# Reordering the pool-queue weight-sum pipeline: load, adds and store of the two alternating staging tiles

A Trainium2 kernel in Tile, reviewed for correctness before it was run.

## The reference

~~~python
import jax, jax.numpy as jnp
from jax import lax
import numpy as np
D_MODEL = 1024
BATCH = 1
SEQ = 1024
DEPTH = 1
DEC_BATCH = 1
DEC_SEQ = 32
PAST_LEN = 512
CHUNK = 64
WINDOW = 128
WIN_CHUNKS = WINDOW // CHUNK
HEAD_DIM = 64
N_HEADS = D_MODEL // HEAD_DIM
N_KV_HEADS = 4
GROUP = N_HEADS // N_KV_HEADS
Q_DIM = N_HEADS * HEAD_DIM
KV_DIM = N_KV_HEADS * HEAD_DIM
CONV_DIM = D_MODEL
CONV_WIDTH = 3
N_MEM = 256
MEM_HEADS = 4
MEM_HEAD_DIM = 64
MEM_DIM = MEM_HEADS * MEM_HEAD_DIM
D_FF = 4 * D_MODEL
EPS = 1e-6
ATTN_SCALE = HEAD_DIM ** -0.5
MEM_SCALE = MEM_HEAD_DIM ** -0.5
IN_COLS = Q_DIM + 2 * KV_DIM + 3 * CONV_DIM + 2 * D_MODEL
SPLITS = (Q_DIM, Q_DIM + KV_DIM, Q_DIM + 2 * KV_DIM, Q_DIM + 2 * KV_DIM + CONV_DIM,
          Q_DIM + 2 * KV_DIM + 2 * CONV_DIM, Q_DIM + 2 * KV_DIM + 3 * CONV_DIM,
          Q_DIM + 2 * KV_DIM + 3 * CONV_DIM + D_MODEL)
kernel_name = 'hybrid_chunk_stream_swa_sink_shortconv_step'
def rms_norm(x, g):
    xf = x.astype(jnp.float32)
    y = xf * lax.rsqrt(jnp.mean(xf * xf, axis=-1, keepdims=True) + EPS)
    return (y * g.astype(jnp.float32)).astype(x.dtype)
def alibi_slopes():
    return jnp.exp2(-8.0 * jnp.arange(1, N_HEADS + 1, dtype=jnp.float32) / N_HEADS)
def sink_softmax(s, sink):
    m = jnp.maximum(jnp.max(s, axis=-1, keepdims=True), sink)
    p = jnp.exp(s - m)
    return p / (jnp.sum(p, axis=-1, keepdims=True) + jnp.exp(sink - m))
def window_attn_prompt(q, k, v, sink):
    B, S = q.shape[0], q.shape[1]
    nb = S // CHUNK
    J = (WIN_CHUNKS + 1) * CHUNK
    pad = ((0, 0), (WIN_CHUNKS * CHUNK, 0), (0, 0), (0, 0))
    kp = jnp.pad(k, pad).reshape(B, nb + WIN_CHUNKS, CHUNK, N_KV_HEADS, HEAD_DIM)
    vp = jnp.pad(v, pad).reshape(B, nb + WIN_CHUNKS, CHUNK, N_KV_HEADS, HEAD_DIM)
    kb = jnp.concatenate([kp[:, j:j + nb] for j in range(WIN_CHUNKS + 1)], axis=2)
    vb = jnp.concatenate([vp[:, j:j + nb] for j in range(WIN_CHUNKS + 1)], axis=2)
    qb = q.reshape(B, nb, CHUNK, N_KV_HEADS, GROUP, HEAD_DIM)
    s = jnp.einsum('bnqkgd,bnjkd->bnkgqj', qb, kb, preferred_element_type=jnp.float32) * ATTN_SCALE
    qpos = jnp.arange(S, dtype=jnp.int32).reshape(nb, CHUNK)
    kpos = (jnp.arange(nb, dtype=jnp.int32)[:, None] - WIN_CHUNKS) * CHUNK + jnp.arange(J, dtype=jnp.int32)[None, :]
    dist = jnp.abs(qpos[:, :, None] - kpos[:, None, :]).astype(jnp.float32)
    slopes = alibi_slopes().reshape(N_KV_HEADS, GROUP)
    bias = -slopes[None, None, :, :, None, None] * dist[None, :, None, None, :, :]
    valid = (kpos >= 0)[None, :, None, None, None, :]
    s = jnp.where(valid, s + bias, jnp.finfo(jnp.float32).min)
    sk = sink.astype(jnp.float32).reshape(N_KV_HEADS, GROUP)[None, None, :, :, None, None]
    p = sink_softmax(s, sk)
    o = jnp.einsum('bnkgqj,bnjkd->bnqkgd', p.astype(v.dtype), vb)
    return o.reshape(B, S, Q_DIM)
def window_attn_sample(q, k_new, v_new, k_cache, v_cache, sink):
    Bd, n = q.shape[0], q.shape[1]
    rows = k_cache.shape[1]
    kk = jnp.concatenate([k_cache, k_new], axis=1)
    vv = jnp.concatenate([v_cache, v_new], axis=1)
    qg = q.reshape(Bd, n, N_KV_HEADS, GROUP, HEAD_DIM)
    s = jnp.einsum('bqkgd,bjkd->bkgqj', qg, kk, preferred_element_type=jnp.float32) * ATTN_SCALE
    qpos = PAST_LEN + jnp.arange(n, dtype=jnp.int32)
    kpos = PAST_LEN - rows + jnp.arange(rows + n, dtype=jnp.int32)
    dist = jnp.abs(qpos[:, None] - kpos[None, :]).astype(jnp.float32)
    slopes = alibi_slopes().reshape(N_KV_HEADS, GROUP)
    s = s - slopes[None, :, :, None, None] * dist[None, None, None]
    sk = sink.astype(jnp.float32).reshape(N_KV_HEADS, GROUP)[None, :, :, None, None]
    p = sink_softmax(s, sk)
    o = jnp.einsum('bkgqj,bjkd->bqkgd', p.astype(vv.dtype), vv)
    return o.reshape(Bd, n, Q_DIM)
def memory_kv(mem, g_mem, w_ckv):
    kv = rms_norm(mem, g_mem) @ w_ckv
    mk, mv = jnp.split(kv, 2, axis=-1)
    B = mem.shape[0]
    return (mk.reshape(B, N_MEM, MEM_HEADS, MEM_HEAD_DIM), mv.reshape(B, N_MEM, MEM_HEADS, MEM_HEAD_DIM))
def trunk_layer(x, attn_core, conv_left, mem_k, mem_v, g_mix, w_in, conv_w, w_attn_out, w_conv_out,
                w_mix_out, g_cross, w_cq, w_co, g_mlp, w_up, w_down):
    B, n = x.shape[0], x.shape[1]
    h = rms_norm(x, g_mix)
    z = h @ w_in
    q, k, v, ch, cb, cc, ga, gb = jnp.split(z, SPLITS, axis=-1)
    q = q.reshape(B, n, N_HEADS, HEAD_DIM)
    k = k.reshape(B, n, N_KV_HEADS, HEAD_DIM)
    v = v.reshape(B, n, N_KV_HEADS, HEAD_DIM)
    a = attn_core(q, k, v) @ w_attn_out
    u = cc * ch
    up = jnp.concatenate([conv_left, u], axis=1)
    conv = up[:, 0:n] * conv_w[0]
    for j in range(1, CONV_WIDTH):
        conv = conv + up[:, j:j + n] * conv_w[j]
    bo = (cb * conv) @ w_conv_out
    x = x + (jax.nn.sigmoid(ga) * a + jax.nn.sigmoid(gb) * bo) @ w_mix_out
    hc = rms_norm(x, g_cross)
    cq = (hc @ w_cq).reshape(B, n, MEM_HEADS, MEM_HEAD_DIM)
    s = jnp.einsum('bqhd,bmhd->bhqm', cq, mem_k, preferred_element_type=jnp.float32) * MEM_SCALE
    p = jax.nn.softmax(s, axis=-1)
    co = jnp.einsum('bhqm,bmhd->bqhd', p.astype(mem_v.dtype), mem_v).reshape(B, n, MEM_DIM)
    x = x + co @ w_co
    hm = rms_norm(x, g_mlp)
    x = x + jnp.square(jax.nn.relu(hm @ w_up)) @ w_down
    return x, k, v, up[:, -(CONV_WIDTH - 1):]
def setup_inputs(seed: int = 0) -> dict:
    key = jax.random.key(seed)
    ks = jax.random.split(key, 24)
    f32 = jnp.float32
    win_rows = min(WINDOW, PAST_LEN)
    def nrm(k, shape, scale):
        return jax.random.normal(k, shape, f32) * scale
    def gain(k, shape):
        return 1.0 + 0.05 * jax.random.normal(k, shape, f32)
    return {
        'x_prompt': nrm(ks[0], (BATCH, SEQ, D_MODEL), 1.0),
        'x_sample': nrm(ks[1], (DEC_BATCH, DEC_SEQ, D_MODEL), 1.0),
        'mem_prompt': nrm(ks[2], (BATCH, N_MEM, D_MODEL), 1.0),
        'cache_attn_k': nrm(ks[3], (DEPTH, DEC_BATCH, win_rows, N_KV_HEADS, HEAD_DIM), 1.0),
        'cache_attn_v': nrm(ks[4], (DEPTH, DEC_BATCH, win_rows, N_KV_HEADS, HEAD_DIM), 1.0),
        'state_conv': nrm(ks[5], (DEPTH, DEC_BATCH, CONV_WIDTH - 1, CONV_DIM), 1.0),
        'cache_mem_k': nrm(ks[6], (DEPTH, DEC_BATCH, N_MEM, MEM_HEADS, MEM_HEAD_DIM), 1.0),
        'cache_mem_v': nrm(ks[7], (DEPTH, DEC_BATCH, N_MEM, MEM_HEADS, MEM_HEAD_DIM), 1.0),
        'norm_mix_g': gain(ks[8], (DEPTH, D_MODEL)),
        'w_in': nrm(ks[9], (DEPTH, D_MODEL, IN_COLS), D_MODEL ** -0.5),
        'conv_w': nrm(ks[10], (DEPTH, CONV_WIDTH, CONV_DIM), CONV_WIDTH ** -0.5),
        'attn_sink': nrm(ks[11], (DEPTH, N_HEADS), 0.5),
        'w_attn_out': nrm(ks[12], (DEPTH, Q_DIM, D_MODEL), Q_DIM ** -0.5),
        'w_conv_out': nrm(ks[13], (DEPTH, CONV_DIM, D_MODEL), CONV_DIM ** -0.5),
        'w_mix_out': nrm(ks[14], (DEPTH, D_MODEL, D_MODEL), D_MODEL ** -0.5),
        'norm_cross_g': gain(ks[15], (DEPTH, D_MODEL)),
        'norm_mem_g': gain(ks[16], (DEPTH, D_MODEL)),
        'w_cq': nrm(ks[17], (DEPTH, D_MODEL, MEM_DIM), D_MODEL ** -0.5),
        'w_ckv': nrm(ks[18], (DEPTH, D_MODEL, 2 * MEM_DIM), D_MODEL ** -0.5),
        'w_co': nrm(ks[19], (DEPTH, MEM_DIM, D_MODEL), MEM_DIM ** -0.5),
        'norm_mlp_g': gain(ks[20], (DEPTH, D_MODEL)),
        'w_up': nrm(ks[21], (DEPTH, D_MODEL, D_FF), D_MODEL ** -0.5),
        'w_down': nrm(ks[22], (DEPTH, D_FF, D_MODEL), 0.5 * D_FF ** -0.5),
        'norm_final_g': gain(ks[23], (D_MODEL,)),
    }
def reference(x_prompt, x_sample, mem_prompt, cache_attn_k, cache_attn_v, state_conv, cache_mem_k, cache_mem_v,
              norm_mix_g, w_in, conv_w, attn_sink, w_attn_out, w_conv_out, w_mix_out, norm_cross_g, norm_mem_g,
              w_cq, w_ckv, w_co, norm_mlp_g, w_up, w_down, norm_final_g):
    xp = x_prompt
    xs = x_sample
    prompt_rows = min(WINDOW, xp.shape[1])
    kp_l, vp_l, cp_l, mkp_l, mvp_l = [], [], [], [], []
    ks_l, vs_l, cs_l = [], [], []
    for l in range(DEPTH):
        sink = attn_sink[l]
        shared = (norm_mix_g[l], w_in[l], conv_w[l], w_attn_out[l], w_conv_out[l], w_mix_out[l],
                  norm_cross_g[l], w_cq[l], w_co[l], norm_mlp_g[l], w_up[l], w_down[l])
        mk, mv = memory_kv(mem_prompt, norm_mem_g[l], w_ckv[l])
        zero_left = jnp.zeros((xp.shape[0], CONV_WIDTH - 1, CONV_DIM), xp.dtype)
        xp, kp, vp, cpst = trunk_layer(xp, lambda q, k, v: window_attn_prompt(q, k, v, sink),
                                       zero_left, mk, mv, *shared)
        kp_l.append(kp[:, -prompt_rows:])
        vp_l.append(vp[:, -prompt_rows:])
        cp_l.append(cpst)
        mkp_l.append(mk)
        mvp_l.append(mv)
        kc, vc = cache_attn_k[l], cache_attn_v[l]
        xs, kn, vn, csst = trunk_layer(xs, lambda q, k, v: window_attn_sample(q, k, v, kc, vc, sink),
                                       state_conv[l], cache_mem_k[l], cache_mem_v[l], *shared)
        ks_l.append(kn)
        vs_l.append(vn)
        cs_l.append(csst)
    y_prompt = rms_norm(xp, norm_final_g)
    y_sample = rms_norm(xs, norm_final_g)
    return (y_prompt, y_sample,
            jnp.stack(kp_l), jnp.stack(vp_l), jnp.stack(cp_l), jnp.stack(mkp_l), jnp.stack(mvp_l),
            jnp.stack(ks_l), jnp.stack(vs_l), jnp.stack(cs_l))
_drawn_inputs = setup_inputs
def setup_inputs(seed=0):
    import zlib
    import numpy as np
    out = dict(_drawn_inputs(seed))
    spreads = {}
    factors = {'attn_sink': 6.201, 'norm_cross_g': 8.0}
    for name, (base, spread) in spreads.items():
        noise = np.random.default_rng([zlib.crc32(name.encode()), seed]).standard_normal(out[name].shape)
        drawn = base * np.exp(spread * noise) if base else spread * noise
        out[name] = __import__('jax').numpy.asarray(drawn.astype(out[name].dtype))
    for name, factor in factors.items():
        out[name] = (out[name] * factor).astype(out[name].dtype)
    return out
~~~

## The kernel before

This version passed the check below.

Parts that the change does not touch are left out, as marked.

~~~python
from contextlib import ExitStack
import numpy as np
import concourse.bass as bass
import concourse.tile as tile
from concourse import mybir
from concourse._compat import with_exitstack
from concourse.masks import make_identity
F32 = mybir.dt.float32
F32R = mybir.dt.float32r
AF = mybir.ActivationFunctionType
ALU = mybir.AluOpType
AX = mybir.AxisListType
PSUM = bass.MemoryType.PSUM
DRAM = bass.MemoryType.DRAM
P = 128
D = 1024
NT = 1056
NPR = 1024
CH = [(0, 384), (384, 384), (768, 288)]
NF = 8
HT = 528
QT = 264
KV = 4
EPS = 1e-6
NCT = 6
G_MIX, G_CROSS, G_MEM, G_MLP, G_FIN = 0, 8, 16, 24, 32
# ... lines 27 to 30 left out
NPARAM = 100
@with_exitstack
def hybrid_step(ctx: ExitStack, tc: tile.TileContext, io):
    nc = tc.nc
    act, dve, pool_e, pe, sp = nc.scalar, nc.vector, nc.gpsimd, nc.tensor, nc.sync
    uid = [0]
    def nm(s):
        uid[0] += 1
        return f"{s}_{uid[0]}"
    def opened(name, **kw):
        cm = tc.tile_pool(name=name, **kw)
# ... lines 42 to 44 left out
    misc = ctx.enter_context(tc.tile_pool(name="misc", bufs=1))
    wp = ctx.enter_context(tc.tile_pool(name="wp", bufs=3))
    tp = ctx.enter_context(tc.tile_pool(name="tp", bufs=1))
    ps_cm, ps = opened("ps", bufs=1, space=PSUM)
    dram = ctx.enter_context(tc.tile_pool(name="dram", bufs=1, space=DRAM))
    ga_pool = ctx.enter_context(tc.tile_pool(name="ga", bufs=3))
    prm = misc.tile([P, NPARAM], F32, name="prm")
    ident = misc.tile([P, P], F32, name="ident")
    ones = misc.tile([P, 1], F32, name="ones")
    ones_r = misc.tile([P, P], F32R, name="ones_r")
    nsink = misc.tile([P, 20], F32, name="nsink")
    def col(j):
        return prm[:, j : j + 1]
    def spill(name):
        return [dram.tile([P, NF, n], F32, name=f"{name}{c}") for c, (_, n) in enumerate(CH)]
    ao_d = [[dram.tile([P, 2, n], F32, name=f"ao_d{c}_{kv}") for kv in range(KV)] for c, (_, n) in enumerate(CH)]
    bc_d, m1_d = spill("bc_d"), spill("m1_d")
    xn_d = dram.tile([P, NF, NT], F32, name="xn_d")
    op_d = {k: dram.tile([P, 16, HT], F32, name=f"{k}_d") for k in ("b11", "b21", "b22", "n1", "n3", "t2", "n4")}
    s1_d = dram.tile([P, 16, HT], F32, name="s1_d")
    wsum_d = dram.tile([4, 2, 4, P, 4, 256], F32, name="wsum_d")
    UP = [(8 * g + i, 8 * g + i + 4) for g in range(4) for i in range(4)]
    usum_d = dram.tile([2, P, 2, 2, 512], F32, name="usum_d")
    gsum_d = dram.tile([7, P, 2, 2, 512], F32, name="gsum_d")
    a_d = spill("a_d")
    xs_d = {k: dram.tile([P, 4, 384], F32, name=f"xs_{k}") for k in ("n3", "b22", "n4")}
    mk_d = dram.tile([2, P, 256], F32, name="mk_d")
    mv_d = dram.tile([2, P, 256], F32, name="mv_d")
    def pin(ins):
        return tc.keep_in_program_order(ins)
    def acc_tile(shape):
        return ps.tile(shape, F32, tag="acc", bufs=n_acc, name=nm("acc"))
    n_acc = 3
    def tmp(n, dt=F32):
        return tp.tile([P, n], dt, tag="ct", bufs=NCT, name=nm("ct"))
    def slot(pool, tag, n, dt=F32R, bufs=None):
        return pool.tile([P, n], dt, tag=tag, bufs=bufs, name=nm(tag))
# ... lines 82 to 85 left out
    LOOK = 2
    STOP = ("stop",)
    ready = []
    wpos = [0]
    def split(hi, lo, src):
        act.copy(hi, src)
        dve.tensor_sub(lo, src, hi.bitcast(F32))
    def weight(key):
        name, *at = key
        if name in ("w_down", "w_sum"):
            q, j, t = at
            return (wsum_d if name == "w_sum" else io[name])[j, t, :, :, q].rearrange("i p c -> p i c")
        if name == "g_sum":
            return gsum_d[at[0]][:, at[1]].rearrange("p h c -> p (h c)")
        src = io[name]
        for j in at:
            src = src[j]
        return src
    fetched = []
    third = {}
    def fetch_w(raw=None):
# ... lines 107 to 112 left out
        elif third and third["n"] % 3 == 0:
            raw = third["pool"].tile([P, 4, 256], F32, tag="ws", name=nm("wr3")).rearrange("p q c -> p (q c)")
        else:
            raw = wp.tile([P, 1024], F32, tag="wr", bufs=2, name=nm("wr"))
        src = weight(worder[wpos[0] + len(fetched)])
        load = sp.dma_start(raw.rearrange("p (i c) -> p i c", i=4) if len(src.shape) == 3 else raw, src)
        if third and third["n"] == 3 and third["pool"] is W["pool"]:
            pin(load)
        fetched.append(raw)
    def issue_w(pieces=(slice(0, 1024),)):
        if not fetched:
            fetch_w()
        raw = fetched.pop(0)
        key = worder[wpos[0]]
        hi = wp.tile([P, 1024], F32R, tag="wh", name=nm("wh"))
        lo = wp.tile([P, 1024], F32R, tag="wl", name=nm("wl"))
# ... lines 129 to 131 left out
        else:
            for at in pieces:
                split(hi[:, at], lo[:, at], raw[:, at])
            if key in kept:
                kept[key] = dram.tile([P, 1024], F32, name=nm("wl_d"))
# ... lines 137 to 139 left out
    def next_w(key):
        while len(ready) <= LOOK and wpos[0] < len(worder) and worder[wpos[0]] is not STOP:
            issue_w()
        k, w = ready.pop(0)
        assert k == key, (k, key)
        return w
# ... lines 146 to 149 left out
    def gemm(out, w, acts):
        wh, wl = w
        for k, (hi, lo) in enumerate(acts):
            a = slice(k * P, k * P + P)
            pe.matmul(out, wh[:, a], hi, start=(k == 0), stop=False)
            pe.matmul(out, wh[:, a], lo, start=False, stop=False)
            pe.matmul(out, wl[:, a], hi, start=False, stop=(k == len(acts) - 1))
    def gemm_tok(a, ws, acts, cols):
        for k in range(NF):
# ... lines 159 to 164 left out
    BLOCKS = [[0, 128, 256], [0, 128, 256], [0, 128, 160]]
    R, RC = [None] * 3, [None] * 3
    accs = [None] * 3
    xacc = [None]
    def xacc_tile():
        xacc[0] = tp.tile([P, 1056], F32, tag="xacc", name=nm("xacc"))
        return xacc[0]
    def stats_col(accs, blocks, rcol):
        nb = len(blocks)
        pq = ps.tile([P, nb], F32, tag="pt", bufs=2, name=nm("pq"))
        for j, b in enumerate(blocks):
            for i, acc in enumerate(accs):
                pe.matmul(pq[:, j : j + 1], acc[:, b : b + P], ones, start=(i == 0), stop=(i == len(accs) - 1))
        v, s, y, t = (misc.tile([P, nb], F32, tag=x, bufs=2, name=nm(x)) for x in ("st_v", "st_s", "st_y", "st_t"))
        dve.tensor_scalar(v, pq, 1.0 / D, EPS, op0=ALU.mult, op1=ALU.add)
        act.activation(s, v, AF.Sqrt)
        dve.reciprocal(y, s)
        dve.tensor_mul(t, v, y)
        dve.scalar_tensor_tensor(t, t, -0.5, y, op0=ALU.mult, op1=ALU.mult)
        dve.scalar_tensor_tensor(rcol, t, 1.5, y, op0=ALU.add, op1=ALU.mult)
    def stats_row(blocks, n, rcol):
        pr = ps.tile([P, n], F32, tag="pt", bufs=2, name=nm("pr"))
        dh, dl = tmp(n, F32R), tmp(n, F32R)
        for j, b in enumerate(blocks):
            s, r, eye = slice(j * P, b + P), rcol[:, j : j + 1], ident[:, j * P - b :]
            act.mul(dh[:, s], eye, r)
# ... lines 191 to 194 left out
    def chunk_col(c):
        RC[c] = misc.tile([P, 3], F32, tag=f"rc{c}", name=nm("rc"))
        stats_col(accs[c], BLOCKS[c], RC[c])
    def chunk_row(c):
        n = CH[c][1]
        R[c] = misc.tile([P, n], F32, tag=f"R{c}", name=nm("R"))
# ... lines 201 to 204 left out
    def square_acc(x, f, c, on_pool=False):
# ... lines 206 to 210 left out
        if on_pool:
            pool_e.tensor_tensor(sq, x, x, op=ALU.mult)
        else:
            act.activation(sq, x, AF.Square)
        if f:
            pool_e.tensor_tensor(acc, acc, sq, op=ALU.add)
    def scaled_split(hi, lo, x, g, pinned=lambda x: x):
        pinned(act.mul(hi, x, col(g)))
        pinned(dve.scalar_tensor_tensor(lo, x, col(g), hi.bitcast(F32), op0=ALU.mult, op1=ALU.subtract))
    W = {}
    W["pool"] = ctx.enter_context(tc.tile_pool(name="wsum", bufs=1, reuse_waits="tile"))
# ... lines 222 to 224 left out
    def raw_tile(dt=F32):
        return st.tile([P, NF * 384], dt, tag="raw", bufs=3, name=nm("raw"))
    xg = [[None] * NF for _ in CH]
    start_end = []
    def norm_x():
        spin = tmp(384)
        dve.memset(spin, 1.0)
        for _ in range(6):
            pe.matmul(acc_tile([P, 384]), spin[:, :P], spin, start=True, stop=True)
        pool_e.memset(ones, 1.0)
        first_raw = wp.tile([P, 1024], F32, tag="wr", bufs=2, name=nm("wr"))
        warm = misc.tile([P, 1], F32, name="warm")
# ... lines 237 to 242 left out
        def load_x():
            for c, (o, n) in enumerate(CH):
                raw = raw_tile()[:, : NF * n].rearrange("p (f t) -> p f t", f=NF)
                for a in (0, 1, 2, 4, 6) if c == 0 else (0, 2, 4, 6):
                    b = a + 1 if c == 0 and a < 2 else a + 2
                    sp.dma_start(raw[:, a:b], io[f"x{c}"][:, a:b])
                    if c == a == 0:
                        sp.dma_start(first_raw[:, 256:], weight(worder[0])[:, 256:])
                if c == 0:
                    fetch_w()
                    fetch_w(W["pool"].tile([P, 4, 256], F32, tag="ws", name=nm("ws")).rearrange("p q c -> p (q c)"))
# ... lines 254 to 258 left out
        def squares(c):
            n = CH[c][1]
            acc = st.tile([P, n], F32, tag="sum", bufs=2, name=nm("sum"))
            for f in range(NF):
                sq = st.tile([P, n], F32, tag="sq", bufs=2, name=nm("sq")) if f else acc
# ... lines 264 to 282 left out
        def scaled(c):
            o, n = CH[c]
            chunk_row(c)
            k = kt[:, o : o + n]
            pool_e.tensor_tensor(k, k, R[c], op=ALU.mult)
            for j in range(3):
                v_scale(vs3[c, j], c, j)
        for c, (o, n) in enumerate(CH):
            a = acc_tile([P, n])
            gemm(a, wk, xg[c])
# ... lines 293 to 315 left out
    mrc = st.tile([P, 2], F32, name="mrc")
    mr = st.tile([P, 256], F32, name="mr")
    macc = st.tile([P, 256], F32, name="macc")
# ... lines 319 to 322 left out
    def mem_parts():
        mx = mact.pop()
        his, los = (raw_tile(F32R)[:, : NF * 256].rearrange("p (f t) -> p f t", f=NF) for _ in range(2))
        for f in range(NF):
# ... lines 327 to 342 left out
    def mem_values(*ws):
        v = ps.tile([P, 2, 256], F32, tag="s", name=nm("mv"))
        for j in range(2):
            gemm_tok(v[:, j], ws, mact, slice(j * P, j * P + P))
            if j == 0:
                act.copy(mr, stats_row([0, 128], 256, mrc))
                for i, a in enumerate(mem_banks):
                    mk = tmp(256)
                    dve.tensor_mul(mk, a, mr)
# ... lines 352 to 358 left out
    A = {}
    def open_att():
        closed(st_cm)
        A["cm"], A["pool"] = opened("att", bufs=1, reuse_waits="tile", side="right")
        A["cvt"] = A["pool"].tile([P, NF, 4], F32, name="cvt")
    def at_tile(shape, dt, tag, bufs=1):
        pool = kvp if tag in ("kt", "VS", "QA", "QB", "QC") else A["pool"]
        return pool.tile(shape, dt, tag=tag, bufs=bufs, name=nm(tag))
    vs, qs, ksp, ktt, cst = [], {}, {}, {}, {}
    def vtile(src):
        t = at_tile([P, KV, 2, 64], F32R, "VS", 10)
        s3 = src.rearrange("p (h d) -> p h d", h=KV)
        act.copy(t[:, :, 0], s3)
        dve.tensor_sub(t[:, :, 1], s3, t[:, :, 0].bitcast(F32))
        vs.append(t)
    def do_K(pr, extras=()):
        def fn(w):
            kt = at_tile([P, NT], F32, "kt")
            ktt[pr] = kt
            for c, (o, n) in enumerate(CH):
                a = acc_tile([P, n])
                gemm(a, w, xg[c])
# ... lines 381 to 402 left out
    def do_Q(kv, j, extras=()):
        def fn(w):
            for c, (o, n) in enumerate(CH):
                npr = min(n, NPR - o)
                if j == 0:
# ... lines 408 to 425 left out
    def do_KS(kv):
        hi = at_tile([P, NT], F32R, "KSh", 2)
        lo = at_tile([P, NT], F32R, "KSl", 2)
        rows = slice(64 * (kv % 2), 64 * (kv % 2) + 64)
        src = ktt[kv // 2]
        for e in range(2):
            act.copy(hi[64 * e : 64 * e + 64], src[rows])
        for e in range(2):
            dve.tensor_sub(lo[64 * e : 64 * e + 64], src[rows], hi[rows].bitcast(F32))
        ck = at_tile([P, P], F32, "ck")
        sp.dma_start(ck, io["cache_k"][:, kv])
# ... lines 437 to 444 left out
    class Unit:
        def __init__(self, kv, p):
            self.kv, self.p, self.sample = kv, p, p == 8
        def scores(self):
# ... lines 449 to 462 left out
            self.G, self.nk = G, nk
            w = nk // len(keys)
            sc = ps.tile([P, G, 256], F32, tag="s", name=nm("sc"))
            stl = at_tile([P, G, 257], F32, "S", 2)
            self.stl = stl
            for h in range(G):
                for j, (a, b) in enumerate(keys):
                    pe.matmul(sc[:, h, j * w : j * w + w], q[h], a, start=True, stop=False)
                    pe.matmul(sc[:, h, j * w : j * w + w], q[h], b, start=False, stop=True)
            sink = nsink[:, s0 : s0 + G]
            pool_e.tensor_copy(stl[:, :, nk : nk + 1], sink.rearrange("p (h o) -> p h o", o=1))
            nmx, den, rec = (at_tile([P, G], F32, t, 2) for t in ("nmx", "den", "rec"))
            for h in range(G):
                dve.tensor_tensor_reduce(
                    stl[:, h, :nk], sc[:, h, :nk], bf[h], scale=-1.0, scalar=sink[:, h : h + 1],
                    op0=ALU.add, op1=ALU.min, accum_out=nmx[:, h : h + 1],
                )
            for h in range(G):
# ... lines 481 to 487 left out
        def turn(self):
            self.parts = []
            nkt = self.nk // P
            for t in range(nkt):
                pt = ps.tile([P, self.G * P], F32, tag="pt", bufs=2, name=nm("pt"))
# ... lines 493 to 499 left out
        def values(self):
            w = 32 if self.sample else P
            o = ps.tile([P, 4, w], F32, tag="o", name=nm("o"))
            of = o.rearrange("p h t -> p (h t)")
            for t, (v, ph, pl) in enumerate(self.parts):
                pe.matmul(of, v, ph, start=(t == 0), stop=False)
                pe.matmul(of, v, pl, start=False, stop=(t == len(self.parts) - 1))
            c, at = (2, 256) if self.sample else (self.p // 3, (self.p % 3) * P)
            d = at_tile([P, 2, w], F32, "AO", 2)
            t = at_tile([64, 4, w], F32, "tO")
            act.copy(t, o[64:128])
            for e in range(2):
                dve.tensor_add(d[64 * e : 64 * e + 64], o[0:64, e::2], t[:, e::2])
            queue = pool_e if self.kv == KV - 1 and self.p > 6 else sp
            queue.dma_start(ao_d[c][self.kv][:, :, at : at + w], d)
    def do_conv(which, f, extras=()):
        def fn(w):
            if which == "C":
                cst["t2"] = []
            if which == "H":
                u = at_tile([P, 1060], F32, "u")
                cst["u"] = u
                pool_e.memset(u[:, 0:2], 0.0)
                pool_e.tensor_copy(u[:, 1026:1028], prm[:, STATE0 + 2 * f : STATE0 + 2 * f + 2])
            for c, (o, n) in enumerate(CH):
                npr = min(n, NPR - o)
                a = acc_tile([P, n])
                gemm(a, w, xg[c])
                if which == "C":
                    t = slot(ga_pool, f"Ga{c}", n, F32)
                    dve.tensor_mul(t, a, R[c])
                    pool_e.tensor_tensor(t, t, R[c], op=ALU.mult)
                    cst["t2"].append(t)
                elif which == "H":
# ... lines 534 to 537 left out
                else:
# ... lines 539 to 542 left out
                    for j in (1, 2):
                        dve.scalar_tensor_tensor(s, u[:, o + j : o + j + m], col(CONV0 + 8 * j + f), s, op0=ALU.mult, op1=ALU.add)
                    b = tmp(n)
                    pool_e.tensor_tensor(b[:, :npr], s[:, :npr], R[c][:, :npr], op=ALU.mult)
                    if n > npr:
                        pool_e.tensor_tensor(b[:, npr:], s[:, npr + 2 :], R[c][:, npr:], op=ALU.mult)
                    dve.tensor_mul(b, a, b)
                    sp.dma_start(bc_d[c][:, f], b)
                after(extras, c)
            if which == "H":
                pool_e.tensor_copy(A["cvt"][:, f, 0:2], u[:, 1024:1026])
                pool_e.tensor_copy(A["cvt"][:, f, 2:4], u[:, 1058:1060])
                if f == NF - 1:
                    sp.dma_start(io["o_conv"], A["cvt"])
        return fn
    G = {}
    def gate_slot(c, f):
        n = CH[c][1]
        return slot(ga_pool, f"Ga{c}", n, F32) if f < 3 else slot(G["pool"], f"Gb{c}", n, F32)
    sg = [[None] * NF for _ in CH]
    sa = {}
    def do_gate(to, extras=()):
        def fn(w):
            for c, (o, n) in enumerate(CH):
                a = acc_tile([P, n])
                gemm(a, w, xg[c])
                t = gate_slot(c, 0)
                dve.tensor_mul(t, a, R[c])
                act.activation(t, t, AF.Sigmoid)
                to(c, t)
                after(extras, c)
        return fn
    qt = lambda kv, j: ("w_in", 2 * kv + j)
    conv_w = lambda f, which: ("w_in", 10 + 8 * {"H": 0, "B": 1, "C": 2}[which] + f)
    start_keys = [("w_in", 8), ("w_v", 0), ("w_v", 1)]
    worder.extend(start_keys)
    item(norm_x)
    item(do_Q(0, 0, start_end), qt(0, 0))
    item(do_Q(0, 1), qt(0, 1))
    item(mem_keys(0), ("w_ckv_k", 0))
    item(mem_keys(1), ("w_ckv_k", 1))
    item(mem_values, ("w_ckv_v", 0), ("w_ckv_v", 1))
    item(open_att)
    PAIRS = range(1, NF)
    pieces = [("g", f, q) for f in PAIRS for q in range(2)]
    pieces += [(j, t, i) for j in range(4) for t in range(2) for i in range(4)]
    pieces += [("u", i, q) for i in range(2) for q in range(2)]
    def sum_tile(n):
        if n % 2:
            return xacc_tile()[:, :1024].rearrange("p (q c) -> p q c", q=4)
        return W["pool"].tile([P, 4, 256], F32, tag="ws", name=nm("ws"))
    def sum_step():
        old = W.pop("new", None)
        if pieces:
            at = pieces.pop(0)
            t = sum_tile(len(pieces))
            if at[0] in ("g", "u"):
                kind, f, q = at
                for e in range(2):
                    src = io["w_in"][34 + 8 * e + f] if kind == "g" else io["w_up"][UP[f][e]]
                    src = src.rearrange("p (h c) -> p h c", h=2)
                    pin(pool_e.dma_start(t[:, 2 * e : 2 * e + 2], src[:, :, 256 * q : 256 * q + 256]))
            else:
                pin(pool_e.dma_start(t, io["w_down"][at]))
            W["new"] = at, t
        if old:
            at, t = old
            for to, x, y in ((3, 2, 3), (2, 0, 2), (0, 0, 3), (1, 1, 0)):
                pin(pool_e.tensor_tensor(t[:, to], t[:, x], t[:, y], op=ALU.add))
            if at[0] in ("g", "u"):
                kind, f, q = at
                for w in range(2):
                    pin(pool_e.dma_start((gsum_d[f - 1] if kind == "g" else usum_d[f])[:, w, :, 256 * q : 256 * q + 256], t[:, 2 * w : 2 * w + 2]))
            else:
                pin(pool_e.dma_start(wsum_d[at], t))
    hosts = []
    conv = [(which, f) for f in range(NF) for which in "CHB"]
    take = lambda n: [conv.pop(0) for _ in range(n)]
    hosts += take(6) + [("Q", 1, 0), ("Q", 1, 1)]
    hosts += [("K", 1)] + take(5) + [("Q", 2, 0), ("Q", 2, 1)]
    hosts += take(6) + [("Q", 3, 0), ("Q", 3, 1)]
    hosts += take(7) + [("G", 0)]
    assert not conv and len(hosts) == 32
    for i, h in enumerate(hosts):
        kv, p = i // 8, i % 8
        units = [Unit(kv, p)] + ([Unit(kv, 8)] if p == 7 else [])
        pre = []
        if p == 0:
            pre.append(lambda kv=kv: do_KS(kv))
        pre.append(units[0].scores)
        extras = [(1, units[0].turn), (2, units[0].values)]
        if i == 0:
            extras = [(0, pre.pop()), (2, units[0].turn)]
            first = units[0].values
        if i == 1:
            extras.insert(0, (0, first))
        if p == 7:
            extras += [(0, units[1].scores), (2, units[1].turn), (2, units[1].values)]
        if i % 2 and i > 1 or i > 3:
            extras.append((1, sum_step))
        if h[0] == "Q":
            fn, key = do_Q(h[1], h[2], extras), qt(h[1], h[2])
        elif h[0] == "K":
            fn, key = do_K(h[1], extras), ("w_in", 8 + h[1])
        elif h[0] == "G":
            fn, key = do_gate(lambda c, t: sa.__setitem__((c, 0), t), extras), ("w_in", 34)
        else:
            fn, key = do_conv(*h, extras), conv_w(h[1], h[0])
        item(lambda w, fn=fn, pre=pre: ([e() for e in pre], fn(w)), key)
    Y = {}
    aop = [[None] * NF for _ in CH]
    bcp = [[None] * NF for _ in CH]
    def yslot(c):
        return slot(Y[c if c < 2 else "top"], f"Y{c}", CH[c][1])
    def load_attended(c, k):
        t = tmp(CH[c][1])
        pin(sp.dma_start(t, ao_d[c][k // 2][:, k % 2]))
        hi, lo = aop[c][k] = (yslot(c), yslot(c))
        pin(act.copy(hi, t))
        pin(dve.tensor_sub(lo, t, hi.bitcast(F32)))
    def open_top():
        Y["cm"], Y["top"] = opened("ytop", bufs=16, reuse_waits="tile", side="right")
    def open_y(*_):
        closed(A["cm"])
        closed(kv_cm)
        G["pool"] = ctx.enter_context(tc.tile_pool(name="gb", bufs=5, reuse_waits="tile", side="right"))
# ... lines 669 to 672 left out
    def pump(n):
# ... lines 674 to 677 left out
        coming.clear()
        for into, at, src, cols, get in wanted[:n]:
            t = cols() if callable(cols) else tmp(cols)
            sp.dma_start(t, src)
            coming.append((into, at, t, get))
        del wanted[:n]
    def do_attn_out(f, extras=()):
        def fn(w):
            for c, (o, n) in enumerate(CH):
                a = acc_tile([P, n])
                gemm(a, w, aop[c])
# ... lines 689 to 711 left out
    def gx_sums(k):
        xq["n3"], xq["t2"] = (slot(G["pool"], f"Gb{c}", 384, F32) for c in range(2))
        pin(dve.tensor_sub(xq["n3"], xq["b12"], xq["b22"]))
        pin(dve.tensor_sub(xq["t2"], xq["b11"], xq["n3"]))
        xq["n1"], xq["n4"] = xq.pop("b12"), xq["b21"]
        pin(dve.tensor_sub(xq["n1"], xq["b11"], xq["n1"]))
        sp.dma_start(xs_d["n3"][:, k], xq["n3"])
# ... lines 719 to 726 left out
    def product(acc, w, half, acts, start):
        wh, wl = w
        for k, (hi, lo) in enumerate(acts):
            a = slice(512 * half + k * P, 512 * half + k * P + P)
            pe.matmul(acc, wh[:, a], hi, start=(start and k == 0), stop=False, skip_group_check=True)
            pe.matmul(acc, wh[:, a], lo, start=False, stop=False, skip_group_check=True)
            pe.matmul(acc, wl[:, a], hi, start=False, stop=(k == 3), skip_group_check=True)
# ... lines 734 to 752 left out
    def gate_c2(w):
        n = CH[2][1]
        a = ps.tile([P, n], F32, tag="pt", bufs=2, name=nm("pa"))
# ... lines 756 to 764 left out
    def gate_pair(f):
        def take(key):
            k, w = ready.pop(0)
            assert k == key, (k, key)
            return w
# ... lines 770 to 781 left out
        op = lambda kind: [gop[kind, k] for k in range(4)]
        w1 = take(("w_in", 34 + f))
        if f == 1:
            third.update(n=2, pool=Y["top"])
# ... lines 786 to 792 left out
        A, B, C = (acc_tile([P, 384]) for _ in range(3))
        product(A, w1, 0, op("b11"), True)
        s1 = Y["top"].tile([P, 384], F32, tag="s1", name=nm("s1"))
# ... lines 796 to 812 left out
        u2 = Y["top"].tile([P, 384], F32, tag="u2", name=nm("u2"))
# ... lines 814 to 819 left out
        v = Y["top"].tile([P, 384], F32, tag="v", name=nm("v"))
# ... lines 821 to 832 left out
        fetch_w()
        w2 = take(("w_in", 42 + f))
        product(B, w2, 1, op("n4"), False)
        g21 = gate_slot(0, f)
# ... lines 837 to 849 left out
    b0 = [(0, e) for e in ao(1, range(4))] + [(1, e) for e in ao(1, range(4, NF))] + [(2, e) for e in ao(2, range(4))]
    item(do_gate(hold, b0 + [(2, sum_step)]), ("w_in", 42))
    for f in (2, 3, 4):
        item(gate_a2(f), ("w_in", 34 + f))
    for f in range(NF):
        extras = [(c, sum_step) for c in range(3)]
        if f == 0:
            extras += [(0, e) for e in ao(2, range(4, NF))]
        else:
            extras += [(c, gx_steps.pop(0)) for c in range(3) if gx_steps]
        item(do_attn_out(f, extras), ("w_attn_out", f))
    assert not gx_steps
    item(open_gates)
    for f in PAIRS:
        worder.extend([("w_in", 34 + f), ("g_sum", f - 1, 0), ("g_sum", f - 1, 1), ("w_in", 42 + f)])
        item(lambda f=f: gate_pair(f))
    item(close_gates)
    item(sum_step)
    m_cm = mpool = cr_cm = cr = None
    L, S = {}, {}
    def after_gates():
        nonlocal m_cm, mpool, cr_cm, cr
        assert not pieces and "new" not in W
        closed(x_cm)
        xacc_tile()
# ... lines 875 to 880 left out
    def mslot(n):
        return mpool.tile([P, 384], F32R, tag="M", name=nm("M"))[:, :n]
# ... lines 883 to 886 left out
    def do_conv_out(c, f):
        def fn(w):
# ... lines 889 to 894 left out
            dve.tensor_mul(t, a, sg[c][f])
            (dve if f == NF - 1 else pool_e).tensor_tensor(t, t, t1, op=ALU.add)
            mg[c][f] = (mslot(n), mslot(n))
            split(*mg[c][f], t)
        return fn
    def do_mix(c, f):
        def fn(w):
# ... lines 902 to 909 left out
            xc[c][f] = gain_split(x, G_CROSS + f, c)
            square_acc(x, f, c, on_pool=c > 0 and f < NF - 1)
        return fn
    def mem_key(src, tag, bufs=1):
        t = cr.tile([P, 256], F32, tag="mkr", bufs=2, name=nm("mkr"))
        for e in range(2):
            sp.dma_start(t[64 * e : 64 * e + 64], src)
        hi = cr.tile([P, 256], F32R, tag=f"{tag}h", bufs=bufs, name=nm("mkh"))
        lo = cr.tile([P, 256], F32R, tag=f"{tag}l", bufs=bufs, name=nm("mkl"))
# ... lines 919 to 924 left out
    def mem_val(src, tag):
        t = cr.tile([P, 256], F32, tag="mkr", bufs=2, name=nm("mvr"))
        sp.dma_start(t, src)
        v = cr.tile([P, 4, 2, 64], F32R, tag=tag, name=nm("mv"))
        s3 = t.rearrange("p (h d) -> p h d", h=4)
# ... lines 930 to 955 left out
    class Cross:
        def __init__(self, c, h):
            self.c, self.h, self.sample = c, h, h == 4
        def scores(self):
# ... lines 960 to 964 left out
            else:
                self.n = min(CH[c][1], NPR - CH[c][0])
                G = self.n // P
# ... lines 968 to 970 left out
            sc = ps.tile([P, G, 256], F32, tag="s", name=nm("sc"))
# ... lines 972 to 974 left out
            stl = cr.tile([P, G, 256], F32, tag="S", bufs=2, name=nm("S"))
            nmx, den, rec = (cr.tile([P, G], F32, tag=t, bufs=2, name=nm(t)) for t in ("nmx", "den", "rec"))
# ... lines 977 to 983 left out
        def turn(self):
            self.parts = []
            G = self.G
            for t in range(2):
                pt = ps.tile([P, G, P], F32, tag="pt", bufs=2, name=nm("pt"))
# ... lines 989 to 991 left out
                ph = cr.tile([P, G, w], F32R, tag=f"PTh{t}", name=nm("PTh"))
                pl = cr.tile([P, G, w], F32R, tag=f"PTl{t}", name=nm("PTl"))
                split(ph, pl, pt[:, :, P - w :])
                self.parts.append((ph, pl))
        def values(self):
# ... lines 997 to 1000 left out
            o = ps.tile([P, P if self.sample else self.n], F32, tag="o", name=nm("o"))
            runs = [(h, slice(32 * h, 32 * h + 32)) for h in range(4)] if self.sample else [(self.h, slice(0, self.n))]
            for h, cols in runs:
                for t, (ph, pl) in enumerate(self.parts):
                    v = vals[t][:, h].rearrange("p a d -> p (a d)")
                    for i, p in enumerate((ph, pl)):
                        x = p[:, h] if self.sample else p.rearrange("p b t -> p (b t)")
                        pe.matmul(o[:, cols], v, x, start=(t == 0 and i == 0), stop=(t == 1 and i == 1))
            t = cr.tile([64, o.shape[-1]], F32, tag="tO", name=nm("tO"))
            act.copy(t, o[64:128])
            dve.tensor_add(t, o[0:64], t)
            for h, cols in runs:
                to = slice(256, 288) if self.sample else cols
                hi, lo = co[c][h // 2]
                rows = slice(64 * (h % 2), 64 * (h % 2) + 64)
                act.copy(hi[rows, to], t[:, cols])
                if h % 2 == 0:
                    dve.tensor_sub(lo[rows, to], t[:, cols], hi[rows, to].bitcast(F32))
                else:
                    h0 = cr.tile([64, cols.stop - cols.start], F32R, tag="h0", name=nm("h0"))
                    act.copy(h0, t[:, cols])
                    dve.tensor_sub(lo[rows, to], t[:, cols], h0.bitcast(F32))
    def do_co(c, half):
        def fn(w):
# ... lines 1025 to 1027 left out
            for f in fs:
# ... lines 1029 to 1036 left out
                dve.tensor_add(x, a, x)
                if c and f > 4:
                    sq = tmp(n)
                    act.activation(sq, x, AF.Square)
# ... lines 1041 to 1044 left out
    def open_first():
        closed(m_cm)
        S["l"] = ctx.enter_context(tc.tile_pool(name="first", bufs=4, reuse_waits="tile"))
        S["z"] = ctx.enter_context(tc.tile_pool(name="second", bufs=8, reuse_waits="tile"))
        for f in range(NF):
            z = zslot()
            xa[1][f] = (quarter(z, 0), quarter(z, 1))
            pool_e.dma_start(xa[1][f][1].bitcast(F32)[:, : CH[0][1] - QT], xn_d[:, f, QT : CH[0][1]])
        for name in ("w_cq", "w_co"):
            del kept[name, 1]
    def open_sums():
        closed(cr_cm)
        closed(Y["cm", 1])
        S["s"] = ctx.enter_context(tc.tile_pool(name="sums", bufs=8, reuse_waits="tile"))
# ... lines 1059 to 1070 left out
    def open_second():
# ... lines 1072 to 1074 left out
        S["b"] = ctx.enter_context(tc.tile_pool(name="b22", bufs=8, reuse_waits="tile", side="right"))
        L["cm2"], L["pool2"] = opened("late2", bufs=1, reuse_waits="tile", side="right")
        ps = ctx.enter_context(tc.tile_pool(name="ps2", bufs=1, space=PSUM, reuse_waits="tile"))
    def zslot(dt=F32R):
        return S["z"].tile([P, HT], dt, tag="Z", name=nm("Z"))
    def lslot(dt=F32):
        return S["l"].tile([P, HT], dt, tag="lt", name=nm("lt"))
# ... lines 1082 to 1085 left out
    HA = CH[2][0] - HT
    top = {}
    xa = [[None] * NF for _ in range(2)]
    def normed(c, f):
# ... lines 1090 to 1094 left out
        if c == 1:
            pool_e.dma_start(xa[1][f][1].bitcast(F32)[:, CH[0][1] - QT :], t[:, : HT - CH[1][0]])
        if c == 2:
            top[f] = t
# ... lines 1099 to 1116 left out
    def up_one(i, q):
        def fn(w):
            flush()
            a, b = (acc_tile([P, QT]) for _ in range(2))
            if q == 0 and i < 3:
                s, h = (cr.tile([P, QT], F32, tag=t, name=nm(t)) for t in ("us", "uh"))
# ... lines 1123 to 1130 left out
            put(quarter(op_d["b11"][:, i], q), h)
        return fn, ("w_up", UP[i][0])
    def up_two(i):
        held = []
# ... lines 1135 to 1144 left out
        def second():
            flush()
            w = held.pop()
            h = lslot()
            for q, a in enumerate(held):
                product(a, w, 1, xa[q][4:], False)
                act.activation(quarter(h, q), a, AF.Relu)
            act.activation(h, h, AF.Square)
            put(op_d["b11"][:, i], h)
        return [(first, ("w_up", UP[i][0])), (second,)]
    comb = {}
    def raw(kind, k):
# ... lines 1157 to 1175 left out
    LATE = slice(HA, HT)
    def late_tiles():
# ... lines 1178 to 1180 left out
        tiles += [L["pool"].tile([P, n], F32, tag=f"late{i}", name=nm("late")) for i in range(3)]
        late.update(((kind, k), tiles.pop(0)) for k in range(3) for kind in ("n3", "t2"))
    def sums_first(k):
        if k == 3:
            late.update(((kind, k), tmp(HT - HA)) for kind in ("n3", "t2"))
        n3, t2 = late["n3", k], late["t2", k]
        b12, b22 = top.pop(k), top.pop(k + 4)
        pin(dve.tensor_sub(n3, b12, b22))
        pin(dve.tensor_sub(t2, raw("t2", k)[:, LATE], n3))
# ... lines 1190 to 1201 left out
    def up_ready(i):
        raws[i] = [None, None]
        for w, tag in ((1, "s31"), (0, "s24")):
            t = L["pool"].tile([P, 1024], F32, tag=tag, name=nm(tag))
            sp.dma_start(t.rearrange("p (h c) -> p h c", h=2), usum_d[i][:, w])
            raws[i].append(t)
    def up_second(i):
        raws[i][1] = t = L["pool"].tile([P, 1024], F32, tag="wr2", bufs=2, name=nm("wr2"))
        sp.dma_start(t, io["w_up"][UP[i][1]])
    def up_fetch(i):
        r1 = wp.tile([P, 1024], F32, tag="wr", bufs=2, name=nm("wr"))
        r2 = L["pool"].tile([P, 1024], F32, tag="wr2", bufs=2, name=nm("wr2"))
        sp.dma_start(r1, io["w_up"][UP[i][0]])
        sp.dma_start(r2, io["w_up"][UP[i][1]])
        raws[i] = [r1, r2]
    def up_sums(i):
        r1, r2 = raws[i]
        a, b = slice(0, 512), slice(512, 1024)
        s31 = L["pool"].tile([P, 1024], F32, tag="s31", name=nm("s31"))
        s24 = L["pool"].tile([P, 1024], F32, tag="s24", name=nm("s24"))
        pool_e.tensor_tensor(s31[:, b], r2[:, a], r2[:, b], op=ALU.add)
        pool_e.tensor_tensor(s24[:, a], r1[:, a], s31[:, b], op=ALU.add)
        pool_e.tensor_tensor(s24[:, b], r1[:, b], s24[:, a], op=ALU.add)
        pool_e.tensor_tensor(s31[:, a], r1[:, a], r2[:, a], op=ALU.add)
        raws[i] += [s31, s24]
    def up_issue(i, which, put_off=False):
        if which == 3:
            hi, lo = (L["pool2"].tile([P, 1024], F32R, tag=t, name=nm(t)) for t in ("wh2", "wl2"))
        else:
            hi, lo = (wp.tile([P, 1024], F32R, tag=t, name=nm(t)) for t in ("wh", "wl"))
# ... lines 1232 to 1245 left out
    def doubled(banks, w, half, kind, start):
        for q, bank in enumerate(banks):
            product(bank, w, half, [tuple(quarter(x, q) for x in comb[kind, k]) for k in range(4)], start)
    def wide_tile():
        return ps.tile([P, 2, 512], F32, tag="acc2", bufs=3, name=nm("acc2"))
# ... lines 1251 to 1255 left out
    B = {}
# ... lines 1257 to 1261 left out
    def up_pair(i):
        last = i == len(UP) - 1
        s1, h11 = held[i]
        c = [ps.tile([P, 512], F32, tag="pt", bufs=2, name=nm("pc"))[:, :QT] for _ in range(2)]
# ... lines 1266 to 1287 left out
        else:
# ... lines 1289 to 1291 left out
            up_issue(i + 1, 3)
        if i + 2 < len(UP):
            up_fetch(i + 2)
            up_sums(i + 2)
        flush()
        doubled(c, wset[i, 4], 1, "b22", False)
        h12 = u2s.pop(i)
        for q in range(2):
            dve.tensor_sub(quarter(h12, q), c[q], quarter(h12, q))
# ... lines 1301 to 1337 left out
    KINDS = ["b11", "b21", "n4", "t2", "n3", "n1", "b22"]
# ... lines 1339 to 1359 left out
    def open_down():
# ... lines 1361 to 1363 left out
        S["h"] = ctx.enter_context(tc.tile_pool(name="hpool", bufs=12, reuse_waits="tile"))
# ... lines 1365 to 1419 left out
    NQ = 7
# ... lines 1421 to 1488 left out
    SEGS = [
# ... lines 1490 to 1493 left out
    def squares_of(c, x):
# ... lines 1495 to 1500 left out
        done[c] += 1
    def to_x1(h, f, banks, add=True, last=False):
        for c, at, q, frm in SEGS[h]:
            if banks[q] is None:
# ... lines 1505 to 1544 left out
    def final_last(c):
# ... lines 1546 to 1559 left out
        for i, (j, h) in enumerate([(0, 1), (1, 1), (0, 0), (1, 0), (2, 1), (2, 0)]):
            tag, bufs = homes[i]
            y = wp.tile([P, 512], F32, tag=tag, bufs=bufs, name=nm("y"))
# ... lines 1563 to 1600 left out
_IN = {
# ... lines 1602 to 1608 left out
_OUT = {
# ... lines 1610 to 1636 left out
def kernel(**inputs):
# ... lines 1638 to 1676 left out
    for k, s in _IN.items():
# ... lines 1678 to 1680 left out
        io[k] = nc.dram_tensor(f"in_{k}", s, F32, kind="ExternalInput").ap()
    for k, s in _OUT.items():
        io[k] = nc.dram_tensor(f"out_{k}", s, F32, kind="ExternalOutput").ap()
# ... lines 1684 to 1702 left out
~~~

## The change

The weight sums for the gate, up and down projections are built piece by piece on the pool queue, with one piece loading while the piece before it is added and stored. The change splits the step into `sum_load` and `sum_store` and issues the next load between the second and third of the four adds. The load reuses the tile that the previous step stored, so two adds now run before the queue has to wait for that store to land. The load still overlaps the last two adds and the store.

~~~diff
--- before.py
+++ after.py
@@ -590,32 +590,38 @@
     def sum_tile(n):
         if n % 2:
             return xacc_tile()[:, :1024].rearrange("p (q c) -> p q c", q=4)
         return W["pool"].tile([P, 4, 256], F32, tag="ws", name=nm("ws"))
+    def sum_load():
+        at = pieces.pop(0)
+        t = sum_tile(len(pieces))
+        if at[0] in ("g", "u"):
+            kind, f, q = at
+            for e in range(2):
+                src = io["w_in"][34 + 8 * e + f] if kind == "g" else io["w_up"][UP[f][e]]
+                src = src.rearrange("p (h c) -> p h c", h=2)
+                pin(pool_e.dma_start(t[:, 2 * e : 2 * e + 2], src[:, :, 256 * q : 256 * q + 256]))
+        else:
+            pin(pool_e.dma_start(t, io["w_down"][at]))
+        W["new"] = at, t
+    def sum_store(at, t):
+        if at[0] in ("g", "u"):
+            kind, f, q = at
+            for w in range(2):
+                to = gsum_d[f - 1] if kind == "g" else usum_d[f]
+                pin(pool_e.dma_start(to[:, w, :, 256 * q : 256 * q + 256], t[:, 2 * w : 2 * w + 2]))
+        else:
+            pin(pool_e.dma_start(wsum_d[at], t))
     def sum_step():
         old = W.pop("new", None)
-        if pieces:
-            at = pieces.pop(0)
-            t = sum_tile(len(pieces))
-            if at[0] in ("g", "u"):
-                kind, f, q = at
-                for e in range(2):
-                    src = io["w_in"][34 + 8 * e + f] if kind == "g" else io["w_up"][UP[f][e]]
-                    src = src.rearrange("p (h c) -> p h c", h=2)
-                    pin(pool_e.dma_start(t[:, 2 * e : 2 * e + 2], src[:, :, 256 * q : 256 * q + 256]))
-            else:
-                pin(pool_e.dma_start(t, io["w_down"][at]))
-            W["new"] = at, t
+        for n, (to, x, y) in enumerate(((3, 2, 3), (2, 0, 2), (0, 0, 3), (1, 1, 0))):
+            if n == 2 and pieces:
+                sum_load()
+            if old:
+                t = old[1]
+                pin(pool_e.tensor_tensor(t[:, to], t[:, x], t[:, y], op=ALU.add))
         if old:
-            at, t = old
-            for to, x, y in ((3, 2, 3), (2, 0, 2), (0, 0, 3), (1, 1, 0)):
-                pin(pool_e.tensor_tensor(t[:, to], t[:, x], t[:, y], op=ALU.add))
-            if at[0] in ("g", "u"):
-                kind, f, q = at
-                for w in range(2):
-                    pin(pool_e.dma_start((gsum_d[f - 1] if kind == "g" else usum_d[f])[:, w, :, 256 * q : 256 * q + 256], t[:, 2 * w : 2 * w + 2]))
-            else:
-                pin(pool_e.dma_start(wsum_d[at], t))
+            sum_store(*old)
     hosts = []
     conv = [(which, f) for f in range(NF) for which in "CHB"]
     take = lambda n: [conv.pop(0) for _ in range(n)]
     hosts += take(6) + [("Q", 1, 0), ("Q", 1, 1)]
~~~

## The check

The check is the build for the chip, then a run in the instruction-level simulator with its race detector on. The run must end, and the outputs must be finite and agree with the reference within bounds. The ways it can end:

A. it passes
B. a data race: two accesses to the same memory (SBUF, PSUM or DRAM) that nothing orders, a PSUM bank conflict among them
C. a semaphore race: a wait that different increments can meet, or an increment or clear that is not ordered with a wait and can change what the wait sees
D. deadlock or hang: instructions wait on each other for ever, whether the build finds the cycle, the simulator stops, or the run times out
E. NaN or inf turns up in an output or on the way
F. wrong values: finite, but they differ from the reference by more than the check allows
G. a read of memory that was never written or still holds another tile's data, or an access out of bounds
H. the build refuses the kernel: no space, an operand or instruction that the hardware rules do not allow, or a check of the builder such as low-precision accumulation
I. the chip stops the program with an error

## The review, before the run

**Staging tiles.** `sum_tile(len(pieces))` alternates by parity. There are 14 "g", 32 `w_down` and 4 "u" pieces, 50 in all, so the first call sees 49 (`xacc`), the next 48 (`ws`), and so on. Each tag has one slot, so piece k reuses the slot of piece k-2.

The store of k-2 is issued at the end of step k-1, before anything in step k. The new order in step k is add, add on k-1, load k, add, add on k-1, store k-1. The load waits only for a store earlier in the same pinned order, as far as the slot of piece k-2 goes. The adds before it wait for load k-1, issued one step earlier, and the second of them also for the first. No instruction now waits for a later one, so the move creates no cycle.

**Who holds the tile.** `old = W.pop("new", None)` runs before `sum_load` writes `W["new"] = at, t`, so the new entry cannot overwrite the one in progress. In `sum_step`, `t = old[1]` is taken afresh for each add, and the `t` in `sum_load` is local to that function. The third and fourth adds and `sum_store(*old)` therefore still name piece k-1. This was the place most likely to go wrong in such a split, and it is right.

**Edges of the loop.** In the first step `old` is None. The loop still runs, and `if n == 2 and pieces` loads piece 0. In step 51 `pieces` is empty, `old` is the last piece, four adds run and it is stored. Later calls do nothing.

The visible calls are 29 from the hosts (i = 3 to 31), one in the held gate and 24 in `do_attn_out`, 54 in all, with one more after `close_gates`. At least 51 are needed, so `assert not pieces and "new" not in W` holds as before.

**Arithmetic.** The tuple `((3, 2, 3), (2, 0, 2), (0, 0, 3), (1, 1, 0))` is unchanged and runs in the same order on the same operands. The load goes to the other tile, so it cannot disturb rows 0, 2 or 3 between the halves. The results should be identical bit for bit.

**DMA order.** Within this pipeline the sequence stays load k, store k-1, load k+1, store k. Only adds moved relative to the DMAs. Tile still derives the load-to-add, add-to-store and store-to-reuse waits. The DRAM destinations `gsum_d`, `usum_d` and `wsum_d` are pool tiles and keep the same slices: `to[:, w, :, 256 * q : 256 * q + 256]` is the old expression under a name.

**Pool hazards.** The Trainium skill's GPSIMD Engine Reference warns that consecutive Pool instructions are not ordered across cores when one reads partitions another core wrote. These adds stay on their own partitions, and the dependence from one add to the next is unchanged. No PSUM bank is touched.

**Names and scope.** `n`, `x`, `y` and `to` are local to `sum_step`; `kind, f, q` are local to each helper. `pieces`, `UP`, `W` and `io` are read from the enclosing function as before. A later redefinition of `sum_load` or `sum_store` in the lines left out would break it, but no visible definition uses those names.

**Other users of the slots.** `fetch_w` took `ws` at the start, and `after_gates` calls `xacc_tile()` after the sums. Creation order within each tag is unchanged, since only adds were crossed.

**Least trust.** The moved load shifts the pool timeline, so the scheduler may order unpinned work differently around it. Tile recomputes waits for whatever order results, and first writes per tag stay in code order, so a slot deadlock is unlikely. The left-out code, including what `reuse_waits="tile"` does elsewhere, cannot be checked, but the change does not alter its use.

Chances: A 93%, B 1.5%, C 0.5%, D 2%, E 0.3%, F 0.7%, G 0.5%, H 1.3%, I 0.2%.

Forecast: A

## The result

The version passed the check. It also gave the right result on a Trainium2 chip.

## Why

**What changed.** Both versions issue the same loads, adds and stores on the pool queue. Only the load of the next piece has moved: it was ahead of the four adds on the old piece and is now between the second and the third. No DMA crosses another DMA, because the load still comes before the store of the old piece.

**Slots.** This is the riskiest place, since each of the two tags has one slot. `t = sum_tile(len(pieces))` runs after the pop, so the argument counts 49, 48, 47 and so on. The pieces therefore alternate between `xacc` and `ws`.

Piece k takes the slot of piece k-2. The last access to piece k-2 is `sum_store(*old)` at the end of step k-1, which precedes the load of piece k in code order. The waiter stands after the holder's last use, so the wait ends.

Had both parities used one of these tags, the order would be fatal. The load of piece k would come first, and the third add and the store of piece k-1 would come after it. The load would wait for a slot that only that later store frees, while `pin(...)` asks for program order. That variant was not run.

**The old piece.** `old = W.pop("new", None)` runs before `sum_load` sets `W["new"] = at, t`. Each add then takes `t = old[1]`, and the `t` of `sum_load` is a local of another function. If the load had stayed inline and assigned the same `t`, with `t` taken from `old` once before the loop, the last two adds would have worked on the new piece. The values would then be wrong (not run).

**The sums.** The tuple `((3, 2, 3), (2, 0, 2), (0, 0, 3), (1, 1, 0))` keeps its order. The third add reads row 3, which the first wrote, and the fourth reads row 0, which the third wrote. The load between the halves writes the other tile, so none of these rows can change underneath.

**First and last step.** `if n == 2 and pieces` stands outside `if old`. In the first step `old` is None, and the load still happens. Nested under `if old`, no piece would ever load, and `assert not pieces and "new" not in W` would stop the build at the latest (not run).

In the last working step `pieces` is empty, so no new piece is loaded, while the adds and the store still run.

**Number of steps.** There are 14 + 32 + 4 = 50 pieces, and a pipeline one step deep needs 51 steps. The hosts give 29 calls, the held gate 1 and the attention output 24. The 51st call is therefore the 21st of the attention output, at f = 6 and c = 2. That is before `open_gates` and before `gate_pair`. The "g" pieces come first, so the last store to `gsum_d` stands in the 15th step, still under the hosts. That is far ahead of the `g_sum` keys of `gate_pair` in `worder`, even though weights are fetched a few keys ahead (`LOOK = 2`).

**What the evidence does not settle.** The check passed and the chip gave the right result, but no schedule or timing is shown. Whether the new place for the load saves time is open. The bodies of `after` and `item`, which the count of steps partly rests on, are left out. That the outputs are bit-identical to the earlier version follows from the code but was not compared.

## On a chip

A simulator pass alone does not show how the eight Pool cores run ahead of one another between adds, which the Trainium skill's GPSIMD Engine Reference says happens on silicon when nothing waits. Here the adds combine columns within the same partitions, by the code, and the run on a Trainium2 chip gave the right result. Nothing shown says how the timing on the chip changed.

## The review in hindsight

The forecast was right. The deciding step was "The load waits only for a store earlier in the same pinned order", together with the count of one slot per tag and the alternation by parity. The check that the old piece is popped before the new one is recorded closed the other serious suspicion.

One gap is real. Under other users of the slots it said that `fetch_w` took `ws` "at the start" and named no later use. The printed branch `elif third and third["n"] % 3 == 0` also takes a `ws` tile, and the test `third["pool"] is W["pool"]` shows that the pool may be the same one. The review's own count carried one step on narrows it: the 51st call falls in the attention output at f = 6. That is before `gate_pair`, where the only visible `third.update` stands. That update names `Y["top"]`, and the line that would set `W["pool"]` is left out, so the place of such a later use cannot be read here. The omission did no harm, because the load moved only within `sum_step`, so the order of first writes within the tag is unchanged, as the review also said.

## What to carry to other kernels

When a load moves inside a software pipeline, find whose slot it takes and check that the holder's last access still stands earlier in code order than the load. Count the slots per tag and follow the alternation with real numbers. Then check that the entry being finished is taken out before the new one is recorded, and walk the first step, with nothing old, and the last, with nothing new. Finally, look for every other user of the same tag and place it before or after the pipeline's last step.
